# A change to a kernel

A Trainium2 kernel in raw Bass. Each change is traced through the code before it is run; then its result is given, and at the end why.

## The inputs

From the reference program:

~~~python
D_MODEL = 1024
BATCH = 1
SEQ = 512
DEPTH = 1
GRID_W = 64
CTX_LEN = 256
H_RET = 4
RET_DK = 128
RET_DV = 128
RET_W = H_RET * RET_DV
H_GDN = 4
GDN_DK = 128
GDN_DV = 128
GDN_W = H_GDN * GDN_DV
SHORT_CONV = 3
CHUNK = 128
ROPE_BASE = 10000.0
N_STATE = 2 * RET_W + 2 * GDN_W + 4 * H_GDN
N_QUERY = 2 * RET_W + 2 * GDN_W + 2 * D_MODEL
N_IN = N_STATE + N_QUERY
N_EXPERTS = 64
TOP_K = 8
N_GROUPS = 8
TOPK_GROUPS = 4
D_EXPERT = 256
D_SHARED = 256
ROUTED_SCALE = 2.5
EXPERT_BLOCK = 128
EPS = 1e-6
D_MIX = D_MODEL
CONV_CH = D_MIX // 2
CONV_WIDTH = 31
N_HEADS = 8
HEAD_DIM = (D_MIX - CONV_CH) // N_HEADS
ATTN_W = N_HEADS * HEAD_DIM
NA_ROWS = 8
NA_COLS = 16
QB_W = 16
KB_W = 32
N_EXPERTS_2 = 16
D_EXPERT_2 = 2048
EC_FACTOR = 2
N_MOD = 6
NEG_INF = -1e30
W_IN_COLS = 2 * CONV_CH + 3 * ATTN_W
_drawn_inputs = setup_inputs
def setup_inputs(seed=0):
    out = dict(first_inputs(seed))
    for name, value in second_inputs(seed + 1).items():
        if name != "x":
            out[name + "_2"] = value
    return out
def setup_inputs(seed=0):
    import zlib
    import numpy as np
    out = dict(_drawn_inputs(seed))
    spreads = {}
    factors = {'norm_mix_post': 3.65,
     'norm_ffn_post': 5.486,
     'ret_gn_w': 4.362,
     'gdn_norm_w': 4.1,
     'ctx_2': 3.268,
     'b_mod_2': 4.5,
     'norm_mix_g_2': 8.0,
     'conv_b_2': 8.0,
     'conv_ln_g_2': 8.0,
     'conv_ln_b_2': 8.0,
     'rpb_2': 8.0,
     'norm_ffn_g_2': 8.0}
    for name, (base, spread) in spreads.items():
        noise = np.random.default_rng([zlib.crc32(name.encode()), seed]).standard_normal(out[name].shape)
        drawn = base * np.exp(spread * noise) if base else spread * noise
        out[name] = jnp.asarray(drawn.astype(out[name].dtype))
    for name, factor in factors.items():
        out[name] = (out[name] * factor).astype(out[name].dtype)
    return out
~~~

## The kernel

This version passes the check below. Parts that the changes do not touch are left out, as marked.

~~~python
from contextlib import ExitStack
import concourse.bass as bass
import numpy as np
from concourse import mybir
ALU = mybir.AluOpType
ACT = mybir.ActivationFunctionType
F32 = mybir.dt.float32
I32 = mybir.dt.int32
U32 = mybir.dt.uint32
AX = mybir.AxisListType.X
EPS = 1e-6
NX, NC = 4, 2
# ... lines 13 to 51 left out
    cols, at = {}, 0
# ... lines 53 to 61 left out
def band_tables():
    band, row, column = [], [], []
    for b in (0, 1, 3):
# ... lines 65 to 67 left out
        row.append(kr[None, :] - qr[:, None] + 7)
        column.append(np.clip(kc[None, :] - qc[:, None] + 15, 0, 30))
    return np.stack(band), np.stack(row), np.stack(column)
# ... lines 71 to 78 left out
    def up(self, *step):
        self.n += self.unit
        assert self.total is None or self.n <= self.table[step], (step, self.n)
        if self.total is None:
            self.table[step] = self.n
        return self.sem, self.unit
    def at(self, *step):
        return self.sem, self.table[step] if self.total is not None else 0
# ... lines 87 to 105 left out
class Area:
    def __init__(self, arena, lo, hi):
        self.arena, self.at, self.hi = arena, lo, hi
    def __call__(self, n):
# ... lines 110 to 112 left out
        return self.arena[:, a:a + n]
# ... lines 114 to 121 left out
class Kernel:
    W = 53100
    def __init__(self, nc, ctx, I, out):
        self.nc, self.I, self.out = nc, I, out
        self.S = Signals(nc, ctx)
        self.arena = ctx.enter_context(nc.sbuf_tensor("arena", [128, self.W], F32))
        self.ps = [ctx.enter_context(nc.psum_tensor(f"b{i}", [128, 512], F32)) for i in range(8)]
        cst = Area(self.arena, 0, self.W)
# ... lines 130 to 135 left out
        self.R0 = cst.at
# ... lines 137 to 142 left out
        self.keep1 = ar.at
# ... lines 144 to 148 left out
        self.h2d = dram("h2d", [512, 1024], F32)
        self.h2d2 = self.h2d.rearrange("t (h d) -> (t h) d", h=2)
# ... lines 151 to 153 left out
    def area(self, lo, hi=None):
        return Area(self.arena, lo, hi or self.W)
# ... lines 156 to 159 left out
class Norm:
    def __init__(self, K, name, tiles, bufs, trash, ssc, dstT, banks, shared=True):
        self.shared = shared
        self.K, self.name, self.tiles, self.bufs, self.trash = K, name, tiles, bufs, trash
        self.ssc, self.dstT, self.banks = ssc, dstT, banks
        S = K.S
# ... lines 166 to 183 left out
    def shift(self, e, i):
        n, b = self.name, self.bufs[i % len(self.bufs)]
        e.wait_ge(*self.dve.at(n, "scaled", i))
        e.tensor_tensor(b, b, self.tiles[i][2], ALU.add).then_inc(*(self.pool if self.shared else self.dve).up(n, "row", i))
    def row(self, e, i):
        e.wait_ge(*(self.pool if self.shared else self.dve).at(self.name, "row", i))
    def transpose(self, e, i):
        n, nb, N = self.name, len(self.bufs), len(self.banks)
        self.row(e, i)
# ... lines 193 to 236 left out
    def done(self, e):
        self.out(e, len(self.tiles) - 1)
class Rows:
    def __init__(self, K, name, rows, gains, banks):
        self.K, self.name, self.rows, self.gains, self.banks = K, name, rows, gains, banks
        S = K.S
# ... lines 243 to 271 left out
    def done(self, e):
        for n, row in enumerate(self.rows):
            last = all((r[3] is None) != (row[3] is None) for r in self.rows[n + 1:])
            if last:
                e.wait_ge(*(self.act if row[3] is None else self.dve).at(self.name, n, 1))
def first_rows(K):
    S, C, I, ps, msb, HT = K.S, K.C, K.I, K.ps, K.msb, K.HT
    rows_at = K.area(K.R0, K.R0 + 4096)
    hb, trash = [rows_at(1024) for _ in range(3)], rows_at(1024)
    low, high = K.area(K.keep1, K.keep1 + 17716), K.area(K.keep1 + 27708)
# ... lines 282 to 289 left out
    K.first = dve
# ... lines 291 to 301 left out
    def act(e):
# ... lines 303 to 321 left out
        for g in (2, 3):
            r = slice(32 * g, 32 * g + 2)
            e.activation(msb[r, 0, :], ps[0][r, :], ACT.Copy).then_inc(*act_.up("row", g))
# ... lines 325 to 332 left out
    def dve_(e):
# ... lines 334 to 346 left out
        for g in (0, 1):
            r = slice(32 * g, 32 * g + 2)
            e.tensor_copy(msb[r, 0, :], ps[0][r, :]).then_inc(*dve.up("row", g))
# ... lines 350 to 359 left out
        for c, cols in enumerate((slice(0, 512), slice(512, 768))):
            for k in range(8):
                at = 2 * k + c
                e.tensor_scalar(HT[:, k, cols], HT[:, k, cols], scales[:, at:at + 1], mods[:, at:at + 1],
                                ALU.mult, ALU.add).then_inc(*dve.up("tokens", c, k))
    def pool(e):
        e.wait_ge(*dve.at("scales"))
    def pe(e):
# ... lines 368 to 384 left out
        for g in range(4):
            r = slice(32 * g, 32 * g + 2)
            e.wait_ge(*(dve if g < 2 else act_).at("row", g))
# ... lines 388 to 393 left out
def projections(K):
    S, C, I, ps, HT = K.S, K.C, K.I, K.ps, K.HT
    ar = K.area(K.keep1)
    K.FM = FM = ar(12 * 772).rearrange("p (b n) -> p b n", b=12)
    K.RK = RK = ar(3072).rearrange("p (t n) -> p t n", t=6)
    K.RV = RV = ar(3072).rearrange("p (t n) -> p t n", t=6)
    K.RQ = RQ = ar(2048).rearrange("p (t n) -> p t n", t=4)
    GABf = ar(96)
    K.GAB = GABf.rearrange("p (t n) -> p t n", t=6)
    K.keep2 = ar.at
# ... lines 404 to 410 left out
    K.lg, K.alog, K.dtb = lgs[:, 0:8], lgs[:, 8:16], lgs[:, 16:24]
# ... lines 412 to 414 left out
    K.proj_act, K.proj_dve, K.proj_pool, K.came_lg = act_, dve, pool_, came_lg
# ... lines 416 to 427 left out
    of = lambda ci: [i for i, g in enumerate(groups) if g[1] == ci]
# ... lines 429 to 439 left out
    def pe(e):
        for i, (kind, ci, dst, where, _) in enumerate(groups):
            if i == 1:
                e.wait_ge(*K.first.at("tokens", 1, 7))
# ... lines 444 to 455 left out
            for k in range(8):
# ... lines 457 to 460 left out
                elif kind in "gvq":
                    f, lo, n = where
                    if i == 0:
                        e.wait_ge(*K.first.at("tokens", 0, k))
# ... lines 465 to 478 left out
    def act(e):
        e.wait_ge(*K.first.at("tokens", 1, 7))
# ... lines 481 to 488 left out
    def dve_(e):
        e.wait_ge(*K.first.at("tokens", 1, 7))
# ... lines 491 to 512 left out
    def pool(e):
        e.wait_ge(*K.first.at("tokens", 1, 7))
# ... lines 515 to 518 left out
    K.wrq, K.came_wrq = wr[0], came_w[0]
    K.rope_k = Rope(K, "k", RK)
    K.rope_q = Rope(K, "q", RQ)
    return pe, dve_, act, pool, sp
class Rope:
    def __init__(self, K, name, M):
        C, S = K.C, K.S
# ... lines 526 to 528 left out
        self.u = [K.arena[:, K.X0 + k * 1024:K.X0 + (k + 1) * 1024].rearrange("p (t h d) -> p t h d", t=4, h=4) for k in range(3)]
        h4 = M[:, 0:4, :].rearrange("p t (h z d) -> p t h z d", h=4, z=2)
        self.t1, self.t2 = h4[:, :, :, 0, :], h4[:, :, :, 1, :]
    def dve(self, e):
# ... lines 533 to 538 left out
        e.tensor_tensor(self.t2, self.t2, u[0], ALU.add).then_inc(*v.up(n, "done"))
# ... lines 540 to 546 left out
        S, I = K.S, K.I
        self.K, self.mring = K, mring
# ... lines 549 to 597 left out
def by_heads(K):
    S, FM, ps = K.S, K.FM, K.ps
    ar = K.area(K.keep2)
    ar(128), ar(36)
    K.KT = KT = ar(3072).rearrange("p (h n) -> p h n", h=4)
    K.QT = QT = ar(2048).rearrange("p (h n) -> p h n", h=4)
    K.KM = KM = ar(3072).rearrange("p (t n) -> p t n", t=6)
    K.VM = VM = ar(3072).rearrange("p (t n) -> p t n", t=6)
    K.keep3 = ar.at
    GQ = K.arena[:, K.R0:K.R0 + 2048].rearrange("p (t n) -> p t n", t=4)
# ... lines 608 to 611 left out
    K.heads_mm, K.heads_dve, K.heads_act, K.heads_pool = mm, dve, act_, pool_
# ... lines 613 to 689 left out
    def pool(e):
# ... lines 691 to 700 left out
        e.wait_ge(*K.rope_k.v.at("k", "done"))
# ... lines 702 to 706 left out
def all_of(e, *signals):
    for s in signals:
        e.wait_ge(*s.end())
def retention(K):
    S, C, ps = K.S, K.C, K.ps
    RK, RV, RQ, FM, GAB = K.RK, K.RV, K.RQ, K.FM, K.GAB
    lg, alog, dtb = K.lg, K.alog, K.dtb
    fa = K.area(K.keep1, K.keep1 + 3088)
# ... lines 715 to 722 left out
    K.keep4 = ar.at
    ra = K.area(K.R0, K.R0 + 4096)
    K.RO = RO = ra(2048).rearrange("p (t n) -> p t n", t=4)
    K.GO = ra(2048).rearrange("p (t n) -> p t n", t=4)
# ... lines 727 to 729 left out
    K.LA = LA = K.tiny(48).rearrange("p (t n) -> p t n", t=6)
    K.BE = BE = K.tiny(48).rearrange("p (t n) -> p t n", t=6)
# ... lines 732 to 735 left out
    K.ret = (mm, dve, act_, pool_)
# ... lines 737 to 753 left out
    def pe(e):
        all_of(e, K.heads_dve, K.heads_act)
        e.wait_ge(*K.rope_q.v.at("q", "done"))
# ... lines 757 to 785 left out
    def act(e):
        all_of(e, K.heads_mm, K.heads_dve, K.rope_q.v)
# ... lines 788 to 810 left out
    def dve_(e):
        all_of(e, K.heads_mm, K.heads_act)
# ... lines 813 to 815 left out
        e.tensor_tensor(DT, DT, per_col(C["up"], 4), ALU.mult).then_inc(*dve.up("dt", 0))
# ... lines 817 to 885 left out
def delta_rule(K):
    S, C, ps = K.S, K.C, K.ps
    KT, QT, KM, VM, LA, BE, GO = K.KT, K.QT, K.KM, K.VM, K.LA, K.BE, K.GO
    gw = K.area(K.keep1, K.keep2)
# ... lines 890 to 898 left out
    mring = [K.arena[:, K.keep4:K.keep4 + 1024], K.arena[:, K.keep4 + 1024:K.keep4 + 2048], gw(1024), gw(1024)]
    K.gate0 = K.arena[:, K.keep1 + 13824:K.keep1 + 17408], K.arena[:, K.keep4 + 2048:K.keep4 + 2560]
    K.came_gate0 = S.dma("wout0")
    assert K.keep1 + 17408 <= K.keep2
    rows = ModRows(K, mring, mres)
    mm, dve, act_, pool_ = S("gdn_mm"), S("gdn_dve"), S("gdn_act"), S("gdn_pool")
    K.gdn = (mm, dve, act_, pool_)
    K.modrows = rows
# ... lines 907 to 947 left out
    before = {x: order[i - 7] for i, x in enumerate(order) if i >= 7}
    def evacuated(e, x):
        n, u = x
        if u == "G":
            e.wait_ge(*dve.at(n, "rest"))
# ... lines 953 to 967 left out
    def pe(e):
        all_of(e, *K.ret)
# ... lines 970 to 1068 left out
    def act(e):
        all_of(e, *K.ret)
# ... lines 1071 to 1088 left out
    def act_large(e, n, ph):
        s, d, t = units[n]
        B = sets[n % 3]
        if ph == 0:
# ... lines 1093 to 1100 left out
            e.wait_ge(*dve.at(n, "rest"))
# ... lines 1102 to 1114 left out
    def dve_(e):
        all_of(e, *K.ret)
# ... lines 1117 to 1154 left out
    def dve_large(e, n, ph):
# ... lines 1156 to 1159 left out
        if ph == 0:
# ... lines 1161 to 1170 left out
            e.tensor_tensor(B["neg"][:, 0:4], heads(p[:, :])[:, :, endc], B["g"], ALU.subtract).then_inc(*dve.up(n, "rest"))
# ... lines 1172 to 1201 left out
                    e.tensor_copy(S_[d], p[:, :]).then_inc(*dve.up(n, "S"))
# ... lines 1203 to 1206 left out
                    e.tensor_tensor(S_[d], S_[d], p[:, :], ALU.add).then_inc(*dve.up(n, "S"))
    def pool(e):
        all_of(e, *K.ret)
# ... lines 1210 to 1243 left out
    def sp(e):
        all_of(e, *K.ret)
# ... lines 1246 to 1253 left out
def mixer_out(K):
    S, C, I, ps, HT, X = K.S, K.C, K.I, K.ps, K.HT, K.X
    RO, GO = K.RO, K.GO
    ar = K.area(K.keep1)
# ... lines 1258 to 1268 left out
    K.KFc = KFc = RYf[:, 0:1024].rearrange("p (b n) -> p b n", b=4)
    K.VTc = VTc = RYf[:, 1024:2048].rearrange("p (t n) -> p t n", t=2)
    K.A1x, K.S1x = GYf[:, 0:1024], GYf[:, 1024:2048]
    cbufs = [GT[:, i, 1024:2048] for i in range(2)]
    K.ss2 = ss2 = K.tiny(20)
    K.H2T = K.area(K.base1)(4096).rearrange("p (k n) -> p k n", k=8)
    r1, r2, r3 = K.tiny(16), K.tiny(16), K.tiny(16)
    K.ssm = ssm = K.tiny(12)
    RO3 = RO.rearrange("p t (h d) -> p (t h) d", h=4)
    GO3 = GO.rearrange("p t (h d) -> p (t h) d", h=4)
    q1 = K.arena[:, K.X0:K.X0 + 2048].rearrange("p (a d) -> p a d", a=16)
    q2 = K.arena[:, K.X0 + 2048:K.X0 + 4096].rearrange("p (a d) -> p a d", a=16)
    MT = K.area(K.keep1)(4096).rearrange("p (k n) -> p k n", k=8)
# ... lines 1282 to 1285 left out
    K.mix = (mm, dve, act_, pool_)
    K.came_rows = came_rows
# ... lines 1288 to 1295 left out
    norm = Norm(K, "ffn1", [(X[:, t, :], K.A2, K.S2, t * 128) for t in range(4)],
                [GZf[:, 0:1024], GZf[:, 1024:2048], RGf[:, 1024:2048], RGf[:, 0:1024]], RGf[:, 0:1024],
                ssm[:, 4:8], K.H2T, (0, 1, 2, 3, 6, 7, 4, 5))
    K.norm2, K.rows_first2 = norm, rows2
    came_cx, came_gain2, K.came_h2 = S.dma("cx2"), S.dma("gains2"), S.dma("h2rows")
    kept = K.came_h2
# ... lines 1302 to 1315 left out
    def sp(e):
        all_of(e, *K.gdn)
        all_of(e, K.modrows.mm, K.modrows.dve)
# ... lines 1319 to 1339 left out
        rows.done(e)
        all_of(e, K.modrows.out)
        e.dma_start(K.msb, K.modd).then_inc(*came_rows.up())
        for t in range(4):
# ... lines 1344 to 1346 left out
            e.wait_ge(*norm.pool.at("ffn1", "row", t))
            e.dma_start(K.h2d[t * 128:(t + 1) * 128, :], norm.bufs[t]).then_inc(*kept.up(t))
    def pe(e):
        all_of(e, *K.gdn[1:])
# ... lines 1351 to 1394 left out
        rows.done(e)
# ... lines 1396 to 1448 left out
    def act(e):
        all_of(e, *K.gdn)
        for n in range(6):
            if n == 2:
                all_of(e, K.modrows.out)
# ... lines 1454 to 1511 left out
    def dve_(e):
        all_of(e, *K.gdn)
# ... lines 1514 to 1556 left out
        rows.done(e)
# ... lines 1558 to 1583 left out
    def pool(e):
        all_of(e, *K.gdn)
# ... lines 1586 to 1604 left out
def experts(K):
    S, C, I, ps = K.S, K.C, K.I, K.ps
    H2T = K.H2T
    hi = K.area(K.base1 + 4096, K.keep1)
    XG = [hi(512) for _ in range(4)]
    ar = K.area(K.keep1)
# ... lines 1611 to 1615 left out
    K.after_ring = ar.at
# ... lines 1617 to 1621 left out
    rows = K.area(K.R0, K.R0 + 3072)
# ... lines 1623 to 1643 left out
    rest = [y.rearrange("(p r) d -> p r d", p=128) for y in K.yd[1:]]
# ... lines 1645 to 1681 left out
    def sp(e):
        e.wait_ge(*K.mix[0].at("k", 3))
        K.rows_first2.done(e)
# ... lines 1685 to 1687 left out
        K.norm2.done(e)
        all_of(e, K.came_h2, *K.mix)
        e.wait_ge(*dve.at("clear"))
        for i, y in enumerate(rest):
# ... lines 1692 to 1708 left out
    def pe(e):
        K.norm2.done(e)
# ... lines 1711 to 1816 left out
    def tokens_T(e, i):
# ... lines 1818 to 1821 left out
        if i == 1:
            e.wait_ge(*dve.at("slots"))
# ... lines 1824 to 1827 left out
    def act(e):
        K.norm2.done(e)
# ... lines 1830 to 1843 left out
        e.wait_ge(*dve.at("slots"))
# ... lines 1845 to 1870 left out
        up = XGT[n % 2].rearrange("p c n -> p (c n)")[:, 0:256].rearrange("p (j f) -> p j f", j=2)
# ... lines 1872 to 1883 left out
    def top8(e):
# ... lines 1885 to 1908 left out
        e.tensor_scalar(KP, KP, 4.0, None, ALU.is_lt).then_inc(*dve.up("kept"))
        e.wait_ge(*dve.now())
        e.tensor_scalar(KQ, KP, 1e30, -1e30, ALU.mult, ALU.add).then_inc(*dve.up("kept", 1))
# ... lines 1912 to 1939 left out
    def place(e):
# ... lines 1941 to 2012 left out
        e.scalar_tensor_tensor(out=GI.bitcast(I32), in0=ps[7][:, 0:160], scalar=C["below"], in1=E0, op0=ALU.add, op1=ALU.add).then_inc(*dve.up("slots"))
    def dve_(e):
        K.norm2.done(e)
        all_of(e, K.mix[0])
# ... lines 2017 to 2042 left out
    def pool(e):
        K.norm2.done(e)
        all_of(e, K.came_h2)
# ... lines 2046 to 2051 left out
        e.wait_ge(*dve.at("slots"))
        all_of(e, *began, zeroed)
# ... lines 2054 to 2076 left out
    def more(e):
        all_of(e, came_ov)
# ... lines 2079 to 2100 left out
    def ov_first(e):
        if isinstance(e, Count):
            return
        all_of(e, came_ov)
# ... lines 2105 to 2108 left out
        e.indirect_dma_start(xr, None, K.h2d2, off(gcol.bitcast(U32)), bounds_check=1023, oob_is_err=False).then_inc(o["xg"], 16)
# ... lines 2110 to 2168 left out
    K.moe = (mm, dve, act_, pool_, *yout)
    return pe, dve_, act, pool, sp
def combine(K):
    S, ps, X = K.S, K.ps, K.X
    at = K.area(K.keep1 + 8192)
    late = K.area(K.keep1 + 28672)
# ... lines 2175 to 2182 left out
    K.norm3, K.comb = norm_x, dve
    def sp(e):
        all_of(e, *K.moe)
# ... lines 2186 to 2242 left out
def projections2(K):
    S, I, ps, HT = K.S, K.I, K.ps, K.HT
    ar = K.area(K.keep1 + 2048)
    fm = lambda n: ar(4 * n).rearrange("p (b n) -> p b n", b=4)
    K.QF, K.KF = QF, KF = fm(512), fm(512)
    K.VT = VT = ar(2048).rearrange("p (t n) -> p t n", t=4)
    K.VC, K.CY, K.YCT, K.YAT = VC, CY, YCT, YAT = fm(542), fm(512), fm(512), fm(512)
    ar(128)
    table_at = {6: ar.at, 7: ar.at + 768, 4: K.keep1 + 12536, 5: K.keep1 + 13304}
# ... lines 2252 to 2256 left out
    K.keep5 = ar.at
    table_at.update({h: K.keep5 + 8192 + 768 * h for h in range(4)})
    none_at = K.keep5 + 11776
    none = K.arena[:, none_at:none_at + 256]
    whole = lambda h: K.arena[:, table_at[h]:table_at[h] + 768]
    def bias(h, v):
        a = table_at[h] + 256 * v
        m = (none_at - a) // 256
        return K.arena[:, a:none_at + 256].rearrange("p (a n) -> p a n", n=256)[:, 0:m + 1:m, :]
    K.bias = bias
    K.lnc = lnc = K.tiny(8)
    K.VP = [VT[:, g, :] for g in range(4)] + [gain[:, 0:512], gain[:, 512:1024], K.arena[:, K.keep5 + 11264:K.keep5 + 11776]]
    came_r, came_m = [S.dma(f"rpb{i}") for i in range(4)], S.dma("gnw")
    pairs = K.tiny(7).bitcast(I32)
    came_pairs, kept_v, K.came_vp = S.dma("convw"), S.dma("wrt"), S.dma("xg0")
    wr = [ar(4096), ar(4096), K.area(K.keep1 + 12504)(4096)]
    came_cw, K.came_ln, came_gain = S.dma("convw2"), S.dma("lnr"), S.dma("gains2")
    came_w = [S.dma("win2_0"), S.dma("win2_1"), S.dma("win2_2")]
    mm, dve, act_, pool_ = S("proj2_mm"), S("proj2_dve"), S("proj2_act"), S("proj2_pool")
    K.proj2 = (mm, dve, act_, pool_)
    norm = K.norm3
    K.rows_b2 = rows = Rows(K, "block2b", [(K.G1, 2, "selx", None, 0.0), (K.S2, 3, "selx", None, 0.0), (K.G2, 5, "selx", None, 0.0),
                                           (K.A2, 4, "selx", 0, 1.0)], gain.rearrange("p (n d) -> p n d", n=1), range(4, 8))
    of = {"v": 0, "sg": 1, "vc": 2, "q": 3, "k": 4}
# ... lines 2281 to 2286 left out
    def sp(e):
        for ci in range(5):
            if ci == 2:
                norm.done(e)
# ... lines 2291 to 2294 left out
            if ci == 2:
# ... lines 2296 to 2298 left out
                for h in (0, 1, 2, 3, 6, 7):
                    e.dma_start(whole(h), I["rpb_2"][h]).then_inc(*came_r[h % 4].up(h))
# ... lines 2301 to 2305 left out
        for h in (4, 5):
            e.dma_start(whole(h), I["rpb_2"][h]).then_inc(*came_r[h % 4].up(h))
    def pe(e):
        for i in range(len(groups) - 1):
# ... lines 2310 to 2312 left out
            if i == 2:
                norm.transpose(e, 2)
                norm.transpose(e, 3)
                norm.done(e)
# ... lines 2317 to 2326 left out
            if 12 <= i < 16:
                rows.done(e)
# ... lines 2329 to 2344 left out
    K.proj2_last, K.proj2_out = last_part, lambda e, kind, f: e.wait_ge(*act_.at("out", number[kind, f]))
    def act(e):
        norm.done(e)
# ... lines 2348 to 2366 left out
    K.proj2_out_last = lambda e: out(e, len(groups) - 1)
    def masked(e, h):
        e.wait_ge(*came_r[h % 4].at(h + 4 if h in (2, 3) else h))
        e.scalar_tensor_tensor(out=whole(h), in0=whole(h), scalar=-1.0, in1=mask, op0=ALU.mult,
# ... lines 2371 to 2376 left out
    def dve_(e):
        norm.done(e)
# ... lines 2379 to 2399 left out
    K.conv_done = lambda e: e.wait_ge(*dve.at("tap", 3, 30))
    def pool(e):
        norm.done(e)
# ... lines 2403 to 2407 left out
        rows.done(e)
# ... lines 2409 to 2415 left out
def attention(K):
    S, I, ps = K.S, K.I, K.ps
# ... lines 2418 to 2422 left out
    K.wo = wo = [at_(4096).rearrange("p (k n) -> p k n", k=8) for _ in range(2)]
# ... lines 2424 to 2429 left out
    K.came_wo = came_wo = [S.dma("wo2_0"), S.dma("wo2_1")]
    mm, dve, act_ = S("att_mm"), S("att_dve"), S("att_act")
    proj_dve = K.proj2[1]
    K.att = (mm, dve, act_)
# ... lines 2434 to 2437 left out
    def sp(e):
        all_of(e, K.proj2[0])
        e.dma_start(wo[0], I["w_out_2"][0]).then_inc(*came_wo[0].up())
        e.wait_ge(*dve.at("low", 7, 1))
        e.dma_start(wo[1], I["w_out_2"][1]).then_inc(*came_wo[1].up())
    def pool(e):
        pass
    def pe(e):
        K.conv_done(e)
        for t in range(4):
            K.proj2_out(e, "q", t)
            for b in range(4):
                x = e.transpose(ps[4 + t][:, hs(b)], CY[:, b, hs(t)], K.ident)
            x.then_inc(*mm.up("ym", t))
        K.proj2_last(e, range(0, 4))
        K.proj2_out(e, "k", 0)
        for n in range(2):
            e.wait_ge(*act_.at("ym", 2 * n + 1))
            scores(e, n)
        K.proj2_last(e, range(4, 8))
        for n in range(N):
            if n + 2 < N:
                scores(e, n + 2)
            if n == N - 1:
                back(e)
            spread(e, n)
            if n:
                values(e, n - 1)
        values(e, N - 1)
    def scores(e, n):
        c, b = tile_of(n)
        at_k = 64 * BANDS[b]
        if n >= 2:
            e.wait_ge(*dve.at("low", n - 2, 1))
        if n % 4 == 0 and c:
            K.proj2_out(e, "k", c)
        for i in range(2):
            r = slice(64 * i, 64 * i + 64)
            e.matmul(score(n, i)[:, 0:256], QF[r, c, hs(b)], KF[r, c, at_k:at_k + 256], start=True, stop=False, skip_group_check=True)
        for i in range(2):
            r = slice(64 * i, 64 * i + 64)
            x = e.matmul(score(n, i)[:, 256:512], QF[r, c, hs(b)], KFc[r, c, :], start=False, stop=True, skip_group_check=True)
        x.then_inc(*mm.up("scores", n))
    def spread(e, n):
        e.wait_ge(*dve.at("p", n, 1))
        if n == 0:
            K.proj2_out(e, "k", 1)
        else:
            taken(e, n - 1)
        for i in range(2):
            for k in range(4):
                x = e.transpose(ps[i][:, hs(k)], SB[n % 3][:, i, hs(k)], K.ident)
            x.then_inc(*mm.up("spread", n, i))
    def taken(e, n):
        if n < N - 1:
            e.wait_ge(*act_.at("pt", n, 0))
        else:
            e.wait_ge(*dve.at("pt", n, 0))
        e.wait_ge(*dve.at("pt", n, 1))
    def values(e, n):
        c, b = tile_of(n)
        taken(e, n)
        if n == 0:
            e.wait_ge(*K.came_vp.at("pair", 6))
            K.proj2_out(e, "k", 3)
        if b == 0 and c >= 2:
            e.wait_ge(*act_.at("ya", c - 2))
        for k in range(4):
            for i in range(2):
                h = 2 * c + i
                v = VP[BANDS[b] + 2 * k] if k < 2 else VTc[:, k - 2, :]
                x = e.matmul(ps[2 + c % 2][64 * i:64 * i + 64, hs(b)], v[:, h * 64:(h + 1) * 64], PT[n % 2][:, i, k, :],
                             start=(k == 0), stop=(k == 3), skip_group_check=True)
        x.then_inc(*mm.up("values", n))
    def back(e):
        e.wait_ge(*dve.at("normed", 3))
        e.wait_ge(*dve.at("low", N - 1, 1))
        for b in range(4):
            for t in range(4):
                x = e.transpose(ps[4 + (b + 1) % 4][:, hs(t)], YM[:, t, hs(b)], K.ident)
            x.then_inc(*mm.up("back", b))
    def act(e):
# ... lines 2520 to 2527 stand in the diff
                e.activation(p, p, ACT.Exp, bias=low[:, 2 * n + i:2 * n + i + 1], scale=-1.0,
                             accum_out=z_[:, 2 * n + i:2 * n + i + 1]).then_inc(*act_.up("exp", n, i))
            if n:
                take(e, n - 1)
            if 2 <= n < 6:
                t = n - 2
                e.wait_ge(*dve.at("mean"))
                e.wait_ge(*act_.now())
                e.activation(trash, YM[:, t, :], ACT.Square, bias=m4[:, t:t + 1], accum_out=v4[:, t:t + 1]).then_inc(*act_.up("sq", t))
            if n == 6:
                e.wait_ge(*act_.at("sq", 3))
                e.activation(v4, v4, ACT.Sqrt, bias=K.eps, scale=1.0 / 512).then_inc(*act_.up("std"))
            if n >= 5 and n % 4 == 1:
                ya(e, (n - 5) // 4)
        e.wait_ge(*K.came_ln.at())
        for b in range(4):
            e.wait_ge(*mm.at("back", b))
            e.activation(YCT[:, b, :], ps[4 + (b + 1) % 4][:, :], ACT.Silu, bias=K.lnc[:, 4 + b:5 + b],
                         scale=K.lnc[:, b:b + 1]).then_inc(*act_.up("yc", b))
        ya(e, 3)
    def take(e, n):
        e.wait_ge(*mm.at("spread", n, 0))
        if n >= 2:
            e.wait_ge(*mm.at("values", n - 2))
        e.activation(PT[n % 2][:, 0, :, :], heads(ps[0][:, :]), ACT.Copy).then_inc(*act_.up("pt", n, 0))
    def ya(e, c):
        if c == 0:
            e.wait_ge(*act_.at("sq", 3))
        e.wait_ge(*mm.at("values", 4 * c + 3))
        e.activation(YAT[:, c, :].rearrange("p (r g c) -> p g r c", r=8, g=8),
                     ps[2 + c % 2][:, :].rearrange("p (g r c) -> p g r c", r=8, g=8), ACT.Copy).then_inc(*act_.up("ya", c))
    def dve_(e):
        for n in range(N + 1):
            if n < N:
                lowest(e, n)
            if n:
                divided(e, n - 1)
            if n >= 2:
                spread_out(e, n - 2, 1)
            if n == 0:
                e.wait_ge(*act_.at("ym", 3))
                e.tensor_scalar(m4, m4, -1.0 / 512, None, ALU.mult).then_inc(*dve.up("mean"))
            if n == 7:
                e.wait_ge(*act_.at("std"))
                e.reciprocal(v4, v4).then_inc(*dve.up("rstd"))
            if 8 <= n < 12:
                t = n - 8
                e.wait_ge(*dve.at("rstd"))
                e.tensor_scalar(YM[:, t, :], YM[:, t, :], m4[:, t:t + 1], v4[:, t:t + 1], ALU.add, ALU.mult).then_inc(*dve.up("normed", t))
        for i in range(2):
            spread_out(e, N - 1, i)
    def lowest(e, n):
        c, b = tile_of(n)
        e.wait_ge(*mm.at("scores", n))
        if n == 0:
            e.wait_ge(*K.proj2[3].at("none"))
            e.wait_ge(*mm.at("ym", 3))
        if n >= 3:
            e.wait_ge(*mm.at("spread", n - 3, 1))
        for i in range(2):
            h = 2 * c + i
            if b == 0:
                e.wait_ge(*proj_dve.at("table", h))
            e.tensor_tensor_reduce(out=halves(SB[n % 3][:, i, :]), in0=halves(score(n, i)[:, :]), in1=K.bias(h, KINDS[b]),
                                   scale=1.0, scalar=3.0e38, op0=ALU.add, op1=ALU.min,
                                   accum_out=low[:, 2 * n + i:2 * n + i + 1]).then_inc(*dve.up("low", n, i))
    def divided(e, n):
        z = z_[:, 2 * n:2 * n + 2]
        e.wait_ge(*act_.at("exp", n, 1))
        e.reciprocal(z, z).then_inc(*dve.up("z", n))
        e.wait_ge(*dve.at("z", n))
        for i in range(2):
            p = SB[n % 3][:, i, :]
            e.tensor_scalar(p, p, z[:, i:i + 1], None, ALU.mult).then_inc(*dve.up("p", n, i))
    def spread_out(e, n, i):
        e.wait_ge(*mm.at("spread", n, i))
        if n >= 2:
            e.wait_ge(*mm.at("values", n - 2))
        e.tensor_copy(PT[n % 2][:, i, :, :], heads(ps[i][:, :])).then_inc(*dve.up("pt", n, i))
    return pe, dve_, act, pool, sp
def mixer_out2(K):
    S, ps, X = K.S, K.ps, K.X
    YAT, YCT, wo = K.YAT, K.YCT, K.wo
    lsc = K.CY.rearrange("p b n -> p (b n)")
    otmp = [lsc[:, 0:512], lsc[:, 512:1024]]
# ... lines 2613 to 2619 stand in the diff
    mm, dve, act_ = S("out2_mm"), S("out2_dve"), S("out2_act")
    route_mm = S("ec_mm")
    K.mix2 = (mm, dve, act_)
    K.norm_f = norm = Norm(K, "ffn2", [(X[:, t, :], K.A2, K.S2, t * 128) for t in range(4)], K.H2, lsc[:, 1024:2048],
                           K.ss2[:, 8:12], H2T, range(4))
    groups = [("o", t, c) for t in range(4) for c in range(2)]
    def bank(g):
        return 5 + (2 * g[1] + g[2]) % 3
    def pe(e):
        for i, g in enumerate(groups):
            p = ps[bank(g)]
            if i >= 3:
                e.wait_ge(*dve.at(*groups[i - 3]))
            _, t, c = g
            if t == 0:
                e.wait_ge(*K.came_wo[c].at())
            if i == 0:
                e.wait_ge(*K.att[2].at("yc", 3))
            for k in range(4):
                e.matmul(p[:, :], YCT[:, k, hs(t)], wo[c][:, k, :], start=(k == 0), stop=False)
            if i == 0:
                e.wait_ge(*K.att[2].at("ya", 3))
            for k in range(4):
                x = e.matmul(p[:, :], YAT[:, k, hs(t)], wo[c][:, 4 + k, :], start=False, stop=(k == 3))
            x.then_inc(*mm.up(*g))
            if g[1]:
                if g[2]:
                    norm.transpose(e, g[1] - 1)
                elif g[1] > 1:
                    route(e, g[1] - 2)
        route(e, 2)
        norm.transpose(e, 3)
        route(e, 3)
    def route(e, t):
        norm.out(e, t)
        if t == 0:
            e.wait_ge(*K.came_wr2.at())
        for k in range(8):
            x = e.matmul(ps[4][:, t * 16:t * 16 + 16], H2T[:, k, hs(t)], wrt[:, k, :], start=(k == 0), stop=(k == 7))
        x.then_inc(*route_mm.up("route", t))
    def act(e):
        all_of(e, *K.att)
        for t in range(4):
            e.wait_ge(*dve.at("x", t, 1))
            norm.square(e, t)
            if t:
                norm.out_act(e, t - 1)
        norm.out_act(e, 3)
    def dve_(e):
        all_of(e, *K.att)
        K.rows_b2.done(e)
        for g in groups:
            _, t, c = g
            cs = slice(c * 512, (c + 1) * 512)
            e.wait_ge(*mm.at(*g))
            e.tensor_tensor(otmp[c], ps[bank(g)][:, :], K.G1[:, cs], ALU.mult).then_inc(*dve.up(*g))
            e.wait_ge(*dve.now())
            e.tensor_tensor(X[:, t, cs], X[:, t, cs], otmp[c], ALU.add).then_inc(*dve.up("x", t, c))
            if c:
                norm.scale(e, t)
                if t:
                    norm.out_dve(e, t - 1)
        norm.out_dve(e, 3)
    def pool(e):
        all_of(e, *K.att)
        norm.shifts(e)
    def nothing(e):
        pass
    return pe, dve_, act, pool, nothing
def experts2(K):
    S, C, I, ps, X = K.S, K.C, K.I, K.ps, K.X
    early = K.area(K.base1)
    slots = [early(4096) for _ in range(4)]
    ar = K.area(early.at)
    assert K.H2b is not None and early.at == K.keep1 + 10240
    HID = ar(1024).rearrange("p (c n) -> p c n", c=2)
    SIL = ar(1024).rearrange("p (c n) -> p c n", c=2)
    HT2 = [ar(1024).rearrange("p (c n) -> p c n", c=8) for _ in range(2)]
    Y2 = [ar(512) for _ in range(2)]
    ST = [ar(512) for _ in range(2)]
    assert ar.at <= K.keep1 + 16504
    ar = K.area(K.after2)
    XG, XSf = ar(1024), ar(1024)
    XS = XSf.rearrange("p (k n) -> p k n", k=8)
# ... lines 2704 to 2719 stand in the diff
    AE = SIL[0:16, 0, :]
    ss2 = K.ss2
    came_gf, kept = S.dma("late2"), S.dma("h2rows2")
    came = [S.dma(f"ring{i}") for i in range(NR)]
    came_xg = [S.dma("xs0"), S.dma("xs1")]
    sent = S.dma("out")
    mm, dve, act_, pool_ = S("ec_mm"), S("ec_dve"), S("ec_act"), S("ec_pool")
    norm = K.norm_f
    pieces = []
    for n in range(17):
        if n < 16:
            pieces += [(kind, n, q) for q in range(3 if n == 15 else 4) for kind in "gu"]
        if n > 0:
            pieces += [("d", n - 1, q) for q in range(4)]
        if n == 15:
            pieces[-2:-2] = [("g", 15, 3), ("u", 15, 3)]
    pieces[-1:] = [("d", 15, 3, i) for i in range(2)]
    at = {u: i for i, u in enumerate(pieces)}
    source = {"g": I["w_gate_2"], "u": I["w_up_2"], "d": I["w_down_2"]}
    sums = [ps[4]] * 15 + [ps[0]]
    free_banks = (6, 7, 2, 3, 1, 4, 5)
    late = [(n, t, hf) for n in (14, 15) for t in range(4) for hf in range(2)]
    back_to = {(n, t, hf): ps[6 + hf] for n in range(14) for t in range(4) for hf in range(2)}
    back_to.update({g: ps[free_banks[i % 7]] for i, g in enumerate(late)})
    reused = {g: late[i - 7] for i, g in enumerate(late) if i >= 7}
# ... lines 2745 to 2763 stand in the diff
            if i == 8:
                e.wait_ge(*mm.at("route", 3))
            if i >= NR:
                e.wait_ge(*mm.at("piece", pieces[i - NR]))
            weight, place = source[kind][n, q], i % NR
            if part:
# ... lines 2770 to 2775 stand in the diff
        for t in range(4):
            e.wait_ge(*dve.at("final", t))
            e.dma_start(K.out[0, t * 128:(t + 1) * 128, :], X[:, t, :]).then_inc(*sent.up(t))
        for s in S.by.values():
            if s.total:
                e.wait_ge(*s.end())
    def weights(e, u):
        i = at[u]
        e.wait_ge(*came[i % NR].at("w", i))
        return slots[i % NR]
    def pe(e):
        opened(e)
        e.wait_ge(*dve.at("aff"))
        for t in range(4):
            x = e.transpose(ps[5][0:16, hs(t)], AF[:, t, :], K.ident)
        x.then_inc(*mm.up("affT"))
        e.wait_ge(*dve.at("indices"))
        eye = K.ident[0:16, 0:16].rearrange("p (q o) -> p o q", o=2)
        for o in range(2):
            r = slice(64 * o, 64 * o + 64)
            e.matmul(ps[6][r, 0:16], IXf, K.ident[0:16, 0:16], start=True, stop=True, skip_group_check=True)
            e.matmul(ps[6][r, 16:32], TOPV, K.ident[0:16, 0:16], start=True, stop=True, skip_group_check=True)
            x = e.matmul(ps[6][r, 32:40], IXf, eye[:, o, :], start=True, stop=True, skip_group_check=True)
        x.then_inc(*mm.up("columns"))
        e.wait_ge(*dve.at("columns"))
        tokens_T(e, 0)
        for n in range(17):
            if n < 16:
                gate_up(e, n, range(3 if n == 15 else 4))
            if 0 < n < 15:
                down(e, n - 1, range(4))
            if n == 15:
                down(e, 14, (0, 1))
                gate_up(e, 15, (3,))
                down(e, 14, (2, 3))
            if n < 16:
                for c in range(2):
                    if c:
                        e.wait_ge(*dve.at("hidT", n, 0))
                    elif n:
                        e.wait_ge(*dve.at("hidT", n - 1, 1))
                    e.wait_ge(*dve.at("hid", n, 1))
                    for j in range(4):
                        x = e.transpose(ps[5][:, hs(j)], HID[:, c, hs(j)], K.ident)
                    x.then_inc(*mm.up("hidT", n, c))
            if 0 < n < 15:
                back(e, n - 1)
            if n % 2 and n < 15:
                tokens_T(e, (n + 1) // 2)
        down(e, 15, (0,))
        back(e, 14)
        down(e, 15, (1, 2, 3))
        back(e, 15)
    def tokens_T(e, q):
        e.wait_ge(*came_xg[q % 2].at(q))
        for half in range(2):
            if q:
                e.wait_ge(*dve.at("add", 2 * q - 2, 3, half))
            for j in range(4):
                x = e.transpose(ps[6 + half][:, hs(j)], XG[:, hs(half * 4 + j)], K.ident)
            x.then_inc(*mm.up("tokens", q, half))
    def gate_up(e, n, twos):
        q = n // 2
        e.wait_ge(*act_.at("tokens", q))
        e.wait_ge(*dve.at("tokens", q))
        for two in twos:
            for kind, b in (("g", 0), ("u", 2)):
                w = weights(e, (kind, n, two))
                if two == 0 and n:
                    e.wait_ge(*dve.at("hid", n - 1, 1))
                for kb in (2 * two, 2 * two + 1):
                    for u in range(4):
                        c, hf = u // 2, u % 2
                        x = e.matmul(ps[b + c][64 * hf:64 * hf + 64, :], XS[:, kb, (n % 2) * 64:(n % 2) * 64 + 64],
                                     w[kb % 2][:, u * 512:u * 512 + 512], start=(kb == 0), stop=(kb == 7), skip_group_check=True)
                x.then_inc(*mm.up("piece", (kind, n, two)))
    def down(e, n, qs):
        H, p = HT2[n % 2], sums[n]
        e.wait_ge(*dve.at("hidT", n, 1))
        if 0 < n < 15:
# ... lines 2856 to 2866 left out
    def back(e, n):
        e.wait_ge(*dve.at("st", n))
        e.wait_ge(*dve.at("y", n))
        for t in range(4):
            for hf in range(2):
# ... lines 2872 to 2879 left out
                elif n:
                    e.wait_ge(*dve.at("add", n - 1, 3, hf))
                    if n % 2 == 1:
                        e.wait_ge(*(dve if hf else act_).at("tokens", n // 2))
                else:
                    e.wait_ge(*(dve if hf else act_).at("tokens", 0))
                r = slice(64 * hf, 64 * hf + 64)
                e.matmul(back_to[n, t, hf][:, :], ST[n % 2][r, hs(t)], Y2[n % 2][r, :], start=True, stop=True).then_inc(*mm.up("back", n, t, hf))
    def act(e):
        opened(e)
# ... lines 2890 to 2909 left out
    def tokens_act(e, q):
        if q:
            e.wait_ge(*mm.at("piece", ("u", 2 * q - 1, 3)))
        e.wait_ge(*mm.at("tokens", q, 0))
        e.activation(XS[:, 0:4, :], heads(ps[6][:, :]), ACT.Copy).then_inc(*act_.up("tokens", q))
    def tokens_dve(e, q):
        if q:
            e.wait_ge(*mm.at("piece", ("u", 2 * q - 1, 3)))
        e.wait_ge(*mm.at("tokens", q, 1))
        e.tensor_copy(XS[:, 4:8, :], heads(ps[7][:, :])).then_inc(*dve.up("tokens", q))
    def dve_(e):
        opened(e)
# ... lines 2922 to 2947 left out
        e.wait_ge(*came_gf.end())
# ... lines 2949 to 2980 left out
    def weighted(e, q):
# ... lines 2982 to 2985 left out
        e.tensor_scalar(ST[q % 2], tokens, ID16[:, q:q + 1], W16[:, q:q + 1], ALU.is_equal, ALU.mult).then_inc(*dve.up("st", q))
        e.wait_ge(*mm.at("piece", [u for u in pieces if u[:2] == ("d", q)][-1]))
        e.tensor_tensor(Y2[q % 2], sums[q][:, :], G2h, ALU.mult).then_inc(*dve.up("y", q))
    def final(e, t):
# ... lines 2990 to 2993 left out
        e.wait_ge(*came_gf.end())
        e.scalar_tensor_tensor(out=X[:, t, :], in0=X[:, t, :], scalar=r, in1=gfin, op0=ALU.mult, op1=ALU.mult).then_inc(*dve.up("final", t))
    def pool(e):
        opened(e)
        e.wait_ge(*norm.pool.at("ffn2", "row", 3))
# ... lines 2999 to 3002 left out
        all_of(e, kept)
        e.wait_ge(*dve.at("pairs"))
        for q in range(8):
            if q:
                e.wait_ge(*mm.at("tokens", q - 1, 1))
            e.indirect_dma_start(XG, None, K.h2d, off(IDP.bitcast(U32)[:, q:q + 1])).then_inc(*came_xg[q % 2].up(q))
# ... lines 3009 to 3012 left out
        K = Kernel(nc, ctx, I, out)
# ... lines 3014 to 3040 left out
def layouts(i):
# ... lines 3042 to 3061 left out
    at = [0, 512, 1024, 1536, 2064, 3088, 2576, 3600, 4112, 4624, 5136, 5648]
# ... lines 3063 to 3092 left out
    A["tokens_2"] = np.broadcast_to(np.arange(512, dtype=np.float32), (128, 512))
    A["gfin_2"] = rows(f("norm_final_g_2")).reshape(128, 1024)
# ... lines 3095 to 3099 left out
    band, row, column = band_tables()
    A["rpb_2"] = f("rpb_2")[0][:, row, column].transpose(0, 2, 1, 3).reshape(8, 128, 768)
# ... lines 3102 to 3120 left out
~~~

## The check

Each version is built for the chip and then run in the instruction-level simulator with its race detector on. The run must end, and the outputs must be finite and agree with the reference within bounds. A version can fail by a data race, a semaphore race, a deadlock, NaN or inf, wrong values, a read of memory that it has not written, or a refusal by the build. The simulator fills memory that was never written with NaN and refuses most reads of bytes that still belong to an earlier tile.

## Change 1, to the kernel above

~~~diff
--- before.py
+++ after.py
@@ -2520,8 +2520,9 @@
         for t in range(4):
             e.wait_ge(*mm.at("ym", t))
             e.activation(YM[:, t, :], ps[4 + t][:, :], ACT.Copy, accum_out=m4[:, t:t + 1]).then_inc(*act_.up("ym", t))
-        K.proj2_out_last(e)
         for n in range(N):
+            if n == 2:
+                K.proj2_out_last(e)
             for i in range(2):
                 p = SB[n % 3][:, i, :]
                 e.wait_ge(*dve.at("low", n, i))
@@ -2613,7 +2614,7 @@
     under = K.area(K.keep1 + 16504)
     K.H2Tf, K.H2a, K.wrt2 = under(4096), under(2048), under(128)
     K.after2 = under.at
-    K.H2b = K.arena[:, K.keep1 + 8192:K.keep1 + 10240]
+    K.H2b = K.arena[:, 128:2176]
     K.H2 = [K.H2a[:, 0:1024], K.H2a[:, 1024:2048], K.H2b[:, 0:1024], K.H2b[:, 1024:2048]]
     H2T, wrt = K.H2Tf.rearrange("p (k n) -> p k n", k=8), K.wrt2.rearrange("p (k n) -> p k n", k=8)
     K.came_wr2 = S.dma("wrt2")
@@ -2704,16 +2705,15 @@
     msbf = K.msb.rearrange("p b n -> p (b n)")
     gfin, tokens = msbf[:, 512:1536], msbf[:, 0:512]
     used = Area(K.arena, 128, NCONST)
-    in_consts = used(2048)
+    used(2048)
     G2h = used(512)
     AF, EXf = (used(64).rearrange("p (t n) -> p t n", t=4) for _ in range(2))
     TOPV, IXr, IXf = used(64)[0:16, :], used(64)[0:16, :], used(64)[0:16, :]
     ID16, W16, IDP = used(16), used(16), used(8)
-    one, two, three, held = slots
     late4, rest, rest2 = ar(4096), ar(2048), ar(2048)
-    whole = [one, two, three, late4, None, held, None, K.arena[:, K.R0:K.R0 + 4096], K.H2Tf]
+    whole = [*slots, late4, None, None, K.arena[:, K.R0:K.R0 + 4096], K.H2Tf]
     slots = [x is not None and (x[:, 0:2048], x[:, 2048:4096]) for x in whole]
-    slots[4], slots[6] = (in_consts, rest), (K.H2a, rest2)
+    slots[5], slots[6] = (rest, K.H2b), (rest2, K.H2a)
     NR = len(slots)
     m4, v4 = K.tiny(4), K.tiny(4)
     spare = [K.tiny(1), K.tiny(1)]
@@ -2745,19 +2745,20 @@
     def opened(e):
         all_of(e, *K.mix2)
         K.rows_b2.done(e)
+    def rows_out(e):
+        opened(e)
+        for t in range(4):
+            e.wait_ge(*norm.pool.at("ffn2", "row", t))
+            e.dma_start(K.h2d[t * 128:(t + 1) * 128, :], K.H2[t]).then_inc(*kept.up(t))
+        e.dma_start(tokens, I["tokens_2"]).then_inc(*came_gf.up("tokens"))
+        e.dma_start(gfin, I["gfin_2"]).then_inc(*came_gf.up("gfin"))
     def sp(e):
         all_of(e, *K.att)
         e.dma_start(K.wrt2, I["w_rt_2"].rearrange("p k n -> p (k n)")).then_inc(*K.came_wr2.up())
         for i, (kind, n, q, *part) in enumerate(pieces):
-            if i == 3:
-                opened(e)
-                e.dma_start(tokens, I["tokens_2"]).then_inc(*came_gf.up("tokens"))
-                e.dma_start(gfin, I["gfin_2"]).then_inc(*came_gf.up("gfin"))
-            if i == 5:
-                for t in range(4):
-                    e.wait_ge(*norm.pool.at("ffn2", "row", t))
-                    e.dma_start(K.h2d[t * 128:(t + 1) * 128, :], K.H2[t]).then_inc(*kept.up(t))
-                all_of(e, kept)
+            if i == 4:
+                rows_out(e)
+            if i == 6:
                 norm.done(e)
             if i == 7:
                 e.wait_ge(*pool_.at("g2h", 1))
@@ -2770,6 +2771,8 @@
                 e.dma_start(slots[place][part[0]], weight[:, part[0] * 2048:part[0] * 2048 + 2048]).then_inc(*came[place].up("w", i))
             elif whole[place] is None:
                 e.dma_start(slots[place][0], weight[:, 0:2048]).then_inc(*came[place].up("half", i))
+                if i == 5:
+                    all_of(e, kept)
                 e.dma_start(slots[place][1], weight[:, 2048:4096]).then_inc(*came[place].up("w", i))
             else:
                 e.dma_start(whole[place], weight).then_inc(*came[place].up("w", i))
~~~

### Trace

1. The diff, in order.
 - Attention `act`: `K.proj2_out_last(e)` moves from before the n loop to the top of trip n = 2. It touches proj2's ACT signal, one PSUM bank and KF.
 - mixer_out2: `K.H2b` moves from keep1+8192..10240 to arena columns 128..2176.
 - experts2: `used(2048)` only skips those columns. `whole` becomes s0, s1, s2, s3, late4, None, None, R0, H2Tf, with place 5 = (rest, H2b) and place 6 = (rest2, H2a).
 - New `rows_out`: opened, four h2d row stores, tokens, gfin. It runs at i == 4.
 - `norm.done(e)` moves from i == 5 to i == 6.
 - At i == 5, `all_of(e, kept)` stands between the two half loads.

2. Does the moved `proj2_out_last` still run soon enough? It calls `out(e, len(groups) - 1)` for the last group; that body is left out. PE issues that group's matmuls as `proj2_last(range(0,4))` and `range(4,8)`, both before `spread(e, 0)`. The printed waiters on k,3 are `values(e, 0)` and `scores(e, 12)`.
 - PE trip n=0: scores 2, spread 0. Trip n=1: scores 3, spread 1, values 0, which waits for k,3.
 - ACT trip 0: exp 0. Trip 1: exp 1, take 0. Trip 2: the last out.
 Spread 1 needs `p` 1 (from exp 1) and `taken` 0 (from take 0 and DVE's `spread_out(e, 0, 1)`), none of which waits for the moved call. The call needs only PE work issued before the loop. No cycle closes there.

3. Can the later evacuation collide in PSUM? Waits in the passing code fit banks by group number modulo 8: `proj2_out(e, "q", t)` stands before writes of ps[4+t], k,1 stands before spread writes ps[0] and ps[1], and k,3 before values writes ps[2]. The exact bank expression is left out. The k,3 wait precedes every value write to ps[2] or ps[3], and spread 0 waits only for k,1, which does not change if the last bank is 3. Scores use banks whose earlier ym contents are waited for. Nothing printed turns this into a fault.

4. DVE's `lowest` and `divided` do not wait on k,3. Whether proj2's DVE part does is in left-out lines. The printed `conv_done` wait comes on PE before ym, so that part of the DVE work ends ahead of the moved call.

5. Piece 3 now goes to s3 before `opened`, behind only `all_of(e, *K.att)`. What lives there? `early.at == K.keep1 + 10240`, so s3 is keep1+6144..10240. In projections2, QF is at 2048..4096, KF 4096..6144, VT 6144..8192, VC 8192..10360, CY from 10360. So s3 covers VT and most of VC.
 - VT is read by PE in `values`, whose last increment is inside K.att[0].
 - VT's copy to DRAM precedes the gathers that `came_vp.at("pair", 6)` waits for, on PE before values 0; the issuing lines are left out.
 - VC's taps end before `conv_done`, which is ahead of every ym.
 mixer_out2 uses `lsc` at 10360 and up, YCT, YAT, wo, H2Tf, H2a; none lies below 10240 now that H2b has left. The modulation rows were written while VT was live, so they cannot share 6144..8192. This load is ordered.

6. H2b in the constants: who still reads columns 128..2176 when DVE writes rows 2 and 3? mixer_out2's `dve_` begins with `all_of(e, *K.att)` and `K.rows_b2.done(e)`. The sel matmuls come before rows_b2's results. PE then uses `K.ident`, and ident was outside the range that the old weight half overwrote. The exact constant map is left out, but no printed reader follows. The shape is still [128, 2048] fp32, split at 1024, so `K.H2` keeps valid operands.

7. late4 (after K.after2, XG and XSf) now takes piece 4. `rows_out` at i == 4 calls `opened`, so out2's matmuls, which read wo, have finished. This is as strong as the wait before piece 3 in the old order. tokens and gfin go into msb after the same `opened`.

8. Place 5 by hand. At i = 5, `whole[5] is None`, so SP issues:
 - `slots[5][0]` = rest, signal "half";
 - `all_of(e, kept)`;
 - `slots[5][1]` = H2b, signal "w".
 Readers of the finished rows in H2b: the h2d stores of rows 2 and 3, and PE's `norm.transpose(e, 2)` and `norm.transpose(e, 3)`, because norm's bufs are `K.H2` and H2[2], H2[3] are H2b. The stores are covered by `kept`. Are the transposes?

9. PE order in mixer_out2, last trips: group ("o",3,0): matmuls, `mm.up`, route(1). Group ("o",3,1): matmuls, `x.then_inc(*mm.up(*g))`, then norm.transpose(2). After the loop: route(2), norm.transpose(3), route(3). The last increment of out2_mm is therefore made before both transposes that read H2b.
 What has SP waited for by i = 5? `opened` gives out2_mm, out2_dve, out2_act at their ends, plus rows_b2. `rows_out` gives the pool "row" signals, which say the rows are written, not that PE has read them. `kept` says the store DMAs have landed. Transpose 3 and the stores both start from row 3 and nothing links them afterwards.

10. Could another wait cover it? `norm.done(e)` is `self.out(e, len(self.tiles) - 1)`, the wait on evacuated transposes. It used to run in the i == 5 block before the piece that overwrote the old H2b. It now runs at i == 6, after both halves of piece 5 are issued. The route wait is at i == 8. Could norm's signals be part of K.mix2? K.mix2 holds `S("out2_mm"), S("out2_dve"), S("out2_act")`. Norm's constructor lines are left out, but it has its own `pool`, and other stages call `norm2.done` beside `all_of(e, ..., *K.mix)`, which fits separate signals. So the DMA write of columns 128..2176 is unordered with PE's reads of the same columns.
 In time, the stores' roughly 2 µs fixed cost (Trainium skill, DMA page) may let PE finish first, but that is no order. PE must still do route(2), which waits for `norm.out(e, 2)`, before transpose 3.

11. Place 6 = (rest2, H2a) at i = 6 follows `norm.done`, so it closes. Place 8 (H2Tf) follows the wait on route 3. Place 7's R0 range keeps the g2h wait. Piece slots keep NR = 9, so reuse waits `pieces[i - NR]` stay matched. The "half" and "w" increments on one place's semaphore are both below the value that `weights` waits for, as with the old split places.

12. Weighing: steps 2 to 7 and 11 leave no fault on printed lines. Steps 8 to 10 leave one: the second half of piece 5 is loaded into H2b while transposes of ffn2 rows 2 and 3 may still read it. The values may well come out right, so the race detector should be the first to object. The remaining doubt is Norm's left-out signals. The forecast is a data race in SBUF between SP's DMA write and PE's transpose reads.

Verdict before the run: it fails with a data race (chance of passing: 14 in 100).

### Result

The version failed with a data race.

~~~text
RaceCondition: Single-core race (core 0)
WRITE(arena) without proper synchronization with prior op READ(arena) which is PE instruction #6580, but this WRITE is only synchronized with PE instructions through #6559. The current op is SDMA packets on HWDGE queue of SP (qSPDynamicHW) engines 0,1,2,3,4,5,6,7,8,9,10,11,12,13,14,15 (#319 on engine 0).
Prior Instruction I-8782 :  PE Matmult wait:S[norm_dve]>=38 out=[dt.float32@b3_set:[[512, 128], [1, 128]]] in=[dt.float32@arena_set:[[53100, 128], [1, 128]], dt.float32@arena_set+1664:[[53100, 128], [1, 128]]] start_tensor_calc=True stop_tensor_calc=True is_transpose=True tile_size=(128, 128) tile_position=(0, 0) 
Current Instruction I-19490 :  SP DMACopy wait:S[h2rows2]>=64 out=[dt.float32@arena_set+128:[[53100, 128], [1, 2048]]] in=[dt.float32@in_w_up_2_set+1050624:[[4096, 128], [1, 2048]]] queue=qSPDynamicHW mode=Copy oob_is_err=True cce_op=AluOpType.bypass single_packet=False ant_dge_precooked=True  update:S[ring5]+=16
~~~

## Trying a fix

Steps 8 to 10 found this: SP's write at arena+128, 2048 wide, is piece 5's second half, behind only h2rows2>=64; PE #6580 reads column 1664, inside H2[3], for bank b3. SP's waits reach only #6559. `norm.done(e)` must precede that half.

~~~diff
--- before.py
+++ after.py
@@ -2759,6 +2759,4 @@
             if i == 4:
                 rows_out(e)
-            if i == 6:
-                norm.done(e)
             if i == 7:
                 e.wait_ge(*pool_.at("g2h", 1))
@@ -2774,4 +2772,5 @@
                 if i == 5:
                     all_of(e, kept)
+                    norm.done(e)
                 e.dma_start(slots[place][1], weight[:, 2048:4096]).then_inc(*came[place].up("w", i))
             else:
~~~

The wait on row 3's evacuation orders PE's reads of H2b before the load, and SP's program order carries it to H2a at i = 6. The evacuation needs no weight piece, so no cycle closes. No increment or count changes. The first half of piece 5 still goes out early. What remains is a later fault in left-out readers, such as users of late4 or of the constants; this weighs little, because those columns were already reused after `opened`. Chance of passing: 89 in 100.

The patched version passed the check.

The run confirms that the moved wait clears the reported race and that no later fault shows in the simulator; the patched version was not run on a chip. It cures the fault: SP now waits for row 3's evacuation before it overwrites H2b. The body of `Norm.out`, which `norm.done(e)` calls, is left out; that it waits for this evacuation is inferred, and the clean run bears it out. The first half of piece 5 still goes out early; only its second half waits longer. Placed before both halves, the wait would cure it too, but hold back the first.

## Why change 1 failed

The rule comes from the Trainium skill's overview: engines are independent, and unsynced access to the same memory is a real hazard. In the kernel before the change, `norm.done(e)` stood in the i == 5 block, before the load of place 5, whose tile `held` covered the old H2b, and before place 6, which took H2a. The weights that went over the constants were loaded before it, at i == 4, but no norm buffer lay there then. The change put H2b into those constants and made it half of place 5, and moved `norm.done(e)` behind that load. A chip could transpose weights instead of the row; whether its timing would do so is not run.

The trace in hindsight. The forecast before the run was right. Steps 8 to 10 decided it, with step 9 placing the last out2_mm increment before both transposes. One phrase in step 11 is false: the "half" and "w" increments are "both below the value that `weights` waits for". On first use they bring ring5 to 32 and 48, and `at("w", i)` waits for 48, so the second one reaches it. The result settles step 10's doubt whether Norm has separate signals: the reader waits on `norm_dve`. It also bears out step 6 on ident, since the transpose's other operand is columns 0 to 127. Step 3's bank rule, step 4's DVE part, step 5's store of VT and the place of the modulation rows, and step 7's place of wo rested on left-out lines or inference; the patched version passed with all of these as they stood.

To carry over. When a buffer becomes a DMA target at another point of a load loop, list all its earlier readers and writers: a wait on the stores that read it says nothing of PE transposes of the same rows, and a wait on a stage's matmul signal covers only what precedes its last increment.
